# A change to a kernel

A Trainium2 kernel in raw Bass. Each change is traced through the code before it is run; then its result is given, and at the end why.

## The inputs

From the reference program:

~~~python
D_MODEL = 1024
BATCH = 1
SEQ = 512
DEPTH = 1
DEC_BATCH = 1
DEC_SEQ = 1024
PAST_LEN = 128
GRID_W = 64
N_Q_HEADS = 16
N_KV_HEADS = 4
HEAD_DIM = 64
Q_BLOCK = 128
ROPE_THETA = 10000.0
AXIS_DIM = HEAD_DIM // 2
Q_WIDTH = N_Q_HEADS * HEAD_DIM
KV_WIDTH = N_KV_HEADS * HEAD_DIM
SSM_WIDTH = 512
SSM_GROUP = 16
N_SSM_GROUPS = SSM_WIDTH // SSM_GROUP
SSM_STATE = 64
N_DIRECTIONS = 2
STEP_MIN = 1e-3
STEP_MAX = 1e-1
D_FF = 4 * D_MODEL
EPS = 1e-6
IN_WIDTH = Q_WIDTH + 2 * KV_WIDTH + SSM_WIDTH + 2 * D_MODEL
SPLIT_POINTS = (
    Q_WIDTH,
    Q_WIDTH + KV_WIDTH,
    Q_WIDTH + 2 * KV_WIDTH,
    Q_WIDTH + 2 * KV_WIDTH + SSM_WIDTH,
    Q_WIDTH + 2 * KV_WIDTH + SSM_WIDTH + D_MODEL,
)
kernel_name = "hybrid_gated_s5_axial_gqa_encoder"
_drawn_inputs = setup_inputs
def setup_inputs(seed: int = 0) -> dict:
    key = jax.random.key(seed)
    ks = jax.random.split(key, 24)
    f32 = jnp.float32
    def normal(k, shape, scale):
        return jax.random.normal(k, shape, f32) * scale
    n_idx = jnp.arange(SSM_STATE, dtype=f32)
    lam_shape = (DEPTH, N_DIRECTIONS, N_SSM_GROUPS, SSM_STATE)
    return {
        "x_prompt": jax.random.normal(ks[0], (BATCH, SEQ, D_MODEL), f32),
        "x_sample": jax.random.normal(ks[1], (DEC_BATCH, DEC_SEQ, D_MODEL), f32),
        "norm_mix": 1.0 + normal(ks[2], (DEPTH, D_MODEL), 0.02),
        "w_in": normal(ks[3], (DEPTH, D_MODEL, IN_WIDTH), D_MODEL ** -0.5),
        "q_norm": 1.0 + normal(ks[4], (DEPTH, HEAD_DIM), 0.02),
        "k_norm": 1.0 + normal(ks[5], (DEPTH, HEAD_DIM), 0.02),
        "w_attn_proj": normal(ks[6], (DEPTH, Q_WIDTH, D_MODEL), Q_WIDTH ** -0.5),
        "ssm_lambda_re": -0.5 + normal(ks[7], lam_shape, 0.01),
        "ssm_lambda_im": math.pi * n_idx + normal(ks[8], lam_shape, 0.01),
        "ssm_log_step": jax.random.uniform(ks[9], (DEPTH, N_DIRECTIONS, N_SSM_GROUPS), f32,
                                           math.log(STEP_MIN), math.log(STEP_MAX)),
        "ssm_b_re": normal(ks[10], (DEPTH, N_DIRECTIONS, N_SSM_GROUPS, SSM_STATE, SSM_GROUP), SSM_GROUP ** -0.5),
        "ssm_b_im": normal(ks[11], (DEPTH, N_DIRECTIONS, N_SSM_GROUPS, SSM_STATE, SSM_GROUP), SSM_GROUP ** -0.5),
        "ssm_c_re": normal(ks[12], (DEPTH, N_DIRECTIONS, N_SSM_GROUPS, SSM_GROUP, SSM_STATE), SSM_STATE ** -0.5),
        "ssm_c_im": normal(ks[13], (DEPTH, N_DIRECTIONS, N_SSM_GROUPS, SSM_GROUP, SSM_STATE), SSM_STATE ** -0.5),
        "ssm_d": normal(ks[14], (DEPTH, SSM_WIDTH), 1.0),
        "w_glu_a": normal(ks[15], (DEPTH, SSM_WIDTH, D_MODEL), SSM_WIDTH ** -0.5),
        "w_glu_b": normal(ks[16], (DEPTH, SSM_WIDTH, D_MODEL), SSM_WIDTH ** -0.5),
        "w_out": normal(ks[17], (DEPTH, D_MODEL, D_MODEL), D_MODEL ** -0.5),
        "norm_mlp": 1.0 + normal(ks[18], (DEPTH, D_MODEL), 0.02),
        "w_ff1": normal(ks[19], (DEPTH, D_MODEL, D_FF), D_MODEL ** -0.5),
        "w_ff2": normal(ks[20], (DEPTH, D_FF, D_MODEL), D_FF ** -0.5),
    }
def setup_inputs(seed=0):
    import zlib
    import numpy as np
    out = dict(_drawn_inputs(seed))
    spreads = {}
    factors = {'norm_mix': 8.0, 'q_norm': 8.0, 'k_norm': 8.0, 'ssm_lambda_re': 8.0, 'norm_mlp': 3.251}
    for name, (base, spread) in spreads.items():
        noise = np.random.default_rng([zlib.crc32(name.encode()), seed]).standard_normal(out[name].shape)
        drawn = base * np.exp(spread * noise) if base else spread * noise
        out[name] = __import__('jax').numpy.asarray(drawn.astype(out[name].dtype))
    for name, factor in factors.items():
        out[name] = (out[name] * factor).astype(out[name].dtype)
    return out
~~~

## The kernel

This version passes the check below. Parts that the changes do not touch are left out, as marked.

~~~python
import math
from contextlib import ExitStack
import numpy as np
import concourse.bass as bass
from concourse import mybir
ALU = mybir.AluOpType
ACT = mybir.ActivationFunctionType
AX = mybir.AxisListType
F32 = mybir.dt.float32
F32R = mybir.dt.float32r
P = 128
D_MODEL = 1024
D_FF = 4096
HEAD = 64
NQ, NKV = 16, 4
LEN_A, LEN_B = 512, 1024
TOK = LEN_A + LEN_B
BLK = 512
# ... lines 19 to 24 left out
GROUPS, GC, STATE = 32, 16, 64
# ... lines 26 to 28 left out
def f32(ap):
    return ap.bitcast(F32)
def alone(eng, turn):
    eng.sem_inc(turn, 1)
# ... lines 33 to 39 left out
NCH = CH_A + CH_B
# ... lines 41 to 46 left out
class Stores:
    def __init__(self, nc, ctx):
        sem = lambda name: ctx.enter_context(nc.semaphore(name))
# ... lines 50 to 55 left out
        self.o = [ctx.enter_context(nc.sbuf_tensor(f"a_o{s}", [HEAD, BLK], F32)) for s in range(2)]
# ... lines 57 to 80 left out
def project(nc, st, sh, x_t, w_in, gain, ones_d, qk_gain, head_mean_d, tables_d, lam_d, step_d, b_d, c_d, d_d,
            sign_d, ident_d, proj, roped):
    with ExitStack() as ctx:
        sb = lambda name, shape, dt=F32: ctx.enter_context(nc.sbuf_tensor(name, shape, dt))
        sem = lambda name: ctx.enter_context(nc.semaphore(name))
        x_hi, x_lo, rs, w_raw, w_hi, w_lo, stage = sh.x_hi, sh.x_lo, sh.rs, sh.w_raw, sh.w_hi, sh.w_lo, st.stage
        sq = sb("p1_sq", [P, 2, BLK])
# ... lines 88 to 101 left out
        G = GROUPS
# ... lines 103 to 111 left out
        unit = sb("s_unit", [P, 4, 2, G])
# ... lines 113 to 117 left out
        acc = ctx.enter_context(nc.psum_tensor("p1_acc", [P, 6, BLK], F32))
# ... lines 119 to 164 left out
        def all_pairs(eng, pair):
            pair(0, False, True)
            pair(1, True, True)
            with eng.Fori(2, QK_PAIRS) as i:
                pair(i, True, True)
            pair(QK_PAIRS, True, False)
            with eng.Fori(QK_PAIRS + 1, PAIRS_) as i:
# ... lines 172 to 189 left out
        with nc.Block() as block:
            @block.sync
            def _(sp):
# ... lines 193 to 225 left out
                def place(i, k):
                    t = k + 6 if k < 0 else k
                    head = 4 * i + (2 * (t // NBLK) - (4 if k < 0 else 0))
                    return bass.ds(head * HEAD, P), cols(t % NBLK)
# ... lines 230 to 258 left out
            def _(act):
                act.preload_act_table_set(LN_EXP)
                act.sem_inc(hln_done, 1)
                act.wait_ge(gain_in, 16)
                act.wait_ge(eps_set, 2)
                def high(s, count):
                    act.wait_ge(w_in_s[s], count)
                    act.activation(w_hi[s][:], w_raw[s][:], ACT.Copy).then_inc(whi_ready, 1)
# ... lines 267 to 298 left out
                def pair(i, behind, own):
                    first = is_first(i)
                    if behind and not own:
# ... lines 302 to 304 left out
                        act.activation(unit[:, 0, 1], ang[:, 0], ACT.Sin).then_inc(polar_ready, 1)
                        act.activation(unit[:, 0, 0], ang[:, 1], ACT.Sin, scale=-1.0,
                                       bias=half_pi[:, 0:1]).then_inc(polar_ready, 1)
                    for r in range(6):
# ... lines 309 to 328 left out
                        if has(i, k, behind, own):
# ... lines 330 to 332 left out
                            act.activation(r_hi[:, k % 2], qn[:, k % 2], ACT.Copy).then_inc(hi_ready, 1)
# ... lines 334 to 338 left out
            def _(pool):
# ... lines 340 to 368 left out
                def cmul(out, a, b, t):
# ... lines 370 to 373 left out
                    tt(out[0], t[0], t[1], ALU.subtract)
# ... lines 375 to 382 left out
                for i in range(2):
                    tt(lb[i], unit[:, 0, i], mag[:], ALU.mult)
# ... lines 385 to 387 left out
                for i in range(3):
                    cmul(both(unit[:, i + 1]), both(unit[:, i]), both(unit[:, i]), T4)
                pool.wait_ge(cc_in, 16)
                link(pool.tensor_copy(turn[:, 0, 0], unit[:, 3, 0]))
                tt(turn[:, 0, 1], unit[:, 3, 1], sign[:, 0:1].broadcast_to([P, G]), ALU.mult)
                for j in range(6):
                    cmul(both(turn[:, j + 1]), both(turn[:, j]), both(turn[:, j]), T4)
                tt(T4[0], lb[0], one[0], ALU.subtract)
# ... lines 396 to 400 left out
                tt(fac[:, 1], T4[1], T4[2], ALU.subtract)
                for i in range(2):
                    tt(fac[:, i], fac[:, i], lam_sq[:], ALU.mult)
                e8 = unit[:, 3]
# ... lines 405 to 409 left out
                tt(wf[:, 1], T4[0], T4[1], ALU.subtract)
# ... lines 411 to 416 left out
                for out, a, f in ((sh.bbar, bb_in, f2), (sh.bw, sh.bbar, w2)):
                    for i, (x_, y_, op) in enumerate(((0, 1, ALU.subtract), (1, 0, ALU.add))):
# ... lines 419 to 422 left out
            def _(dve):
                dve.memset(eps[:], EPS).then_inc(eps_set, 1)
                dve.memset(half_pi[:], math.pi / 2).then_inc(eps_set, 1)
                dve.sem_inc(evicted, 6)
                def low(s, count):
                    dve.wait_ge(whi_ready, count)
                    dve.tensor_tensor(w_lo[s][:], w_raw[s][:], f32(w_hi[s][:]),
                                      ALU.subtract).then_inc(wlo_ready, 1)
                dve.wait_ge(gain_in, 16)
                def split(b, k):
                    dve.wait_ge(xhi_ready, b * KD + k + 1)
                    dve.scalar_tensor_tensor(x_lo[:, b, k], x_tile(b, k), g[:, k:k + 1],
                                             f32(x_hi[:, b, k]), ALU.mult,
                                             ALU.subtract).then_inc(xlo_ready, 1)
# ... lines 437 to 452 left out
                def low_half(i, k):
# ... lines 454 to 457 left out
                    dve.tensor_tensor(r_lo[:, k % 2], qn[:, k % 2], f32(r_hi[:, k % 2]),
                                      ALU.subtract).then_inc(lo_ready, 1)
# ... lines 460 to 530 left out
            def _(pe):
# ... lines 532 to 549 left out
                def pair(i, behind, own):
                    first = is_first(i)
                    for r in range(6):
# ... lines 553 to 557 left out
                        for k in range(KD):
                            if first and s == 0:
                                pe.wait_ge(xlo_ready, KD * b + k + 1)
                            mm = three_products(pe, acc[:, r], w_hi[s][:, k], w_lo[s][:, k],
                                                x_hi[:, b, k], x_lo[:, b, k], k == 0, k == KD - 1)
                        mm.then_inc(summed, 1)
# ... lines 564 to 574 left out
def gates_and_states(nc, st, sh, w_in, proj, mix):
    with ExitStack() as ctx:
        sb = lambda name, shape, dt=F32: ctx.enter_context(nc.sbuf_tensor(name, shape, dt))
        sem = lambda name: ctx.enter_context(nc.semaphore(name))
# ... lines 579 to 602 left out
        ps = ctx.enter_context(nc.psum_tensor("s_ps", [P, 8, BLK], F32))
        S_BANK, Y_BANK, G_BANK = 0, 4, 6
# ... lines 605 to 634 left out
        def all_batches(eng, batch):
            with eng.Fori(0, BATCHES - 1) as b:
                batch(b, True)
            batch(BATCHES - 1, False)
        with nc.Block() as block:
            @block.sync
            def _(sp):
# ... lines 642 to 650 left out
                sp.sem_inc(y_out, 16)
                for c in range(NBLK):
                    sp.sem_inc(stored[c], 16)
# ... lines 654 to 685 left out
            def _(act):
                act.preload_act_table(ACT.Gelu_apprx_tanh)
                act.sem_inc(whi_ready, 2)
                act.sem_inc(evicted, 2)
                for s in range(2):
                    act.wait_ge(st.u_v[s], 16 * (GA_T - QK_T) // 2)
                act.sem_inc(y_ready, 1)
                def batch(b, more):
                    def evict(r):
                        act.wait_ge(summed, GB * b + (r + 1))
                        act.wait_ge(stored[r % NBLK], 32 * b + 16 * (r // NBLK) + 16)
                        act.activation(stage[:, cols(r % NBLK)], ps[:, G_BANK + r % 2],
                                       ACT.Copy).then_inc(evicted, 1)
                    def high(s):
                        act.wait_ge(w_in_s[s], 16 * b + 16)
                        act.activation(w_hi[s][:], w_raw[s][:], ACT.Copy).then_inc(whi_ready, 1)
                    evict(0)
                    for i in range(2):
                        act.wait_ge(t_done, 2 * b + (i + 1))
                        act.activation(in_w[:, i], ps[:, S_BANK + i].rearrange("p (g c) -> p g c", g=BATCH),
                                       ACT.Copy).then_inc(t_read, 1)
# ... lines 707 to 714 left out
                    act.activation(y.rearrange("p (b g) k -> p b g k", b=2),
                                   ps[:, Y_BANK:Y_BANK + 2, 0:2 * NCH].rearrange("p b (g k) -> p b g k", g=2),
# ... lines 717 to 722 left out
            def _(pool):
                pool.sem_inc(wlo_ready, 2)
                def rotations(b):
# ... lines 726 to 736 left out
                    for j in range(7):
# ... lines 738 to 742 left out
                        link(pool.tensor_tensor(re[:, :, n:2 * n], a, c, ALU.subtract))
# ... lines 744 to 748 left out
                    pool.sem_inc(rot_ready, 1)
# ... lines 750 to 758 left out
                    pool.sem_inc(decay_ready, 1)
                    assert n_link[0] == G_LINKS, n_link
                def batch(b, more):
# ... lines 762 to 765 left out
                    def low(s):
                        pool.wait_ge(whi_ready, 2 * b + (s + 3))
                        pool.tensor_tensor(w_lo[s][:], w_raw[s][:], f32(w_hi[s][:]),
                                           ALU.subtract).then_inc(wlo_ready, 1)
# ... lines 770 to 783 left out
            def _(dve):
                def batch(b):
# ... lines 786 to 805 left out
                    tt(in_t[:, 0], wide[0], wide[1], ALU.subtract)
# ... lines 807 to 813 left out
                    tt(out_w[:, 0], wide[0], wide[1], ALU.subtract)
                    tt(wide[0], power(p_lag, 0), chan(sh.cc, 1), ALU.mult)
                    tt(wide[1], power(p_lag, 1), chan(sh.cc, 0), ALU.mult)
                    dve.scalar_tensor_tensor(out_w[:, 1], wide[0], -1.0, wide[1], ALU.mult,
                                             ALU.subtract).then_inc(out_ready, 1)
                    dve.wait_ge(out_ready, b + 1)
                    s_re, s_im = ps[:, S_BANK:S_BANK + BATCH, 0:NCH], ps[:, S_BANK:S_BANK + BATCH, NCH:2 * NCH]
# ... lines 821 to 828 left out
                    tt(gin[1], gin[1], gt[1], ALU.subtract)
                    view = lambda bank: ps[0:GC, bank].rearrange("p (g l c) -> p g l c", g=BATCH, l=8)
# ... lines 831 to 850 left out
                    tt(gin[0], gt[0], gt[1], ALU.subtract)
# ... lines 852 to 859 left out
            def _(pe):
                pe.sem_inc(y_done, 1)
                flat = lambda t: t.rearrange("p l c -> p (l c)")
                def gate(b, r):
# ... lines 864 to 868 left out
                    for k in range(KD):
                        mm = three_products(pe, ps[:, G_BANK + r % 2], w_hi[s][:, k], w_lo[s][:, k],
                                            sh.x_hi[:, c, k], sh.x_lo[:, c, k], k == 0, k == KD - 1)
                    mm.then_inc(summed, 1)
                with pe.Fori(0, BATCHES) as b:
                    gate(b, 0)
                    pe.wait_ge(in_ready, b + 1)
                    for x in range(2):
                        for j in range(BATCH):
                            mm = pe.transpose(ps[:, S_BANK + x, j * P:(j + 1) * P], flat(in_t[:, x, j]), sh.ident[:])
                        mm.then_inc(t_done, 1)
                    gate(b, 1)
                    pe.wait_ge(t_read, 2 * b + 2)
                    pe.wait_ge(u_in, 16 * 2 * CHUNK * b + 16 * 2 * CHUNK)
                    for j in range(BATCH):
                        for x in range(2):
                            mm = pe.matmul(ps[:, S_BANK + j, x * NCH:(x + 1) * NCH], in_w[:, x, j], u[:, j],
                                           start=True, stop=True)
                    mm.then_inc(s_done, 1)
                    pe.wait_ge(out_ready, b + 1)
                    pe.wait_ge(y_ready, b + 1)
                    alone(pe, pe_turn)
                    for d, rows in enumerate((slice(0, 64), slice(64, 128))):
                        for j in range(BATCH):
                            for x in range(2):
                                mm = pe.matmul(ps[0:GC, Y_BANK + d, j * P:(j + 1) * P], bbar_b[rows, x, j],
                                               flat(out_w[rows, x, j]), start=(x == 0), stop=(x == 1))
                    mm.then_inc(r_done, 1)
                    for r in (2, 3, 4):
                        gate(b, r)
                    pe.wait_ge(local_in, 16 * CHUNK * b + 16 * CHUNK)
                    pe.wait_ge(h_ready, b + 1)
                    for j in range(BATCH):
                        out = ps[:, Y_BANK + j // 2, (j % 2) * NCH:(j % 2 + 1) * NCH]
                        pe.matmul(out, local[:, j], u[:, j], start=True, stop=False)
                        pe.matmul(out, flat(out_w[:, 0, j]), groups(gin[0])[:, j], start=False, stop=False)
                        mm = pe.matmul(out, flat(out_w[:, 1, j]), groups(gin[1])[:, j], start=False, stop=True)
                    mm.then_inc(y_done, 1)
                    gate(b, 5)
QKP = 4
LAG = 3
def attention(nc, st, roped, proj, ident_d, mix):
    with ExitStack() as ctx:
        sb = lambda name, shape, dt=F32: ctx.enter_context(nc.sbuf_tensor(name, shape, dt))
        sem = lambda name: ctx.enter_context(nc.semaphore(name))
        k1 = sb("a_k1", [P, NKV, TOK], F32R)
        k2 = sb("a_k2", [P, NKV, TOK], F32R)
        KT = TOK // P
        v1 = sb("a_v1", [P, KT, NKV, P], F32R)
        v2 = sb("a_v2", [P, KT, NKV, P], F32R)
        v_raw = sb("a_vraw", [P, 2, TOK])
        ident = sb("a_ident", [P, P])
        q1 = [sb(f"a_q1{s}", [P, BLK], F32R) for s in range(NKV)]
        q2 = [sb(f"a_q2{s}", [P, BLK], F32R) for s in range(NKV)]
        nmax = [sb(f"a_nmax{s}", [P, BLK // P], F32R) for s in range(NKV)]
        p32 = [sb(f"a_p32{s}", [P, BLK]) for s in range(QKP)]
        p_hi = [sb(f"a_phi{s}", [P, BLK], F32R) for s in range(QKP)]
        p_lo = [sb(f"a_plo{s}", [P, BLK], F32R) for s in range(QKP)]
        den = [sb(f"a_den{s}", [HEAD, BLK]) for s in range(2)]
        o = st.o
        ps = ctx.enter_context(nc.psum_tensor("a_ps", [P, 8, BLK], F32))
        ST_BANK, O_BANK, MX_BANK = 0, 2, 4
        V_BANKS = 4
        k_first_in = [sem(f"a_k_first_in{s}") for s in range(2)]
        k_in = [sem(f"a_k_in{s}") for s in range(2)]
        v_in = sem("a_v_in")
        ones_set = sem("a_ones_set")
        q_in = [sem(f"a_q_in{s}") for s in range(NKV)]
        nmax_in = [sem(f"a_nmax_in{s}") for s in range(NKV)]
        stored = st.attention
        v_turned = sem("a_v_turned")
        v1_ready = sem("a_v1_ready")
        v2_ready = sem("a_v2_ready")
        max_mm = sem("a_max_mm")
# ... lines 943 to 950 stand in the diff
        normed = sem("a_normed")
        class Seq:
            def __init__(self, u0, s0, n, iters, kt0, blk0):
                self.u0, self.s0, self.n, self.iters, self.kt0, self.blk0 = u0, s0, n, iters, kt0, blk0
        A = Seq(0, 0, LEN_A // P, 4, 0, 0)
        B = Seq(16, 16 * A.n, LEN_B // P, 8, LEN_A // P, 1)
        SEQS = (A, B)
        STEPS = B.s0 + 32 * B.n
        def for_iterations(eng, sq, body):
            body(0, False)
            with eng.Fori(1, sq.iters - 1) as it:
                body(it, False)
            body(sq.iters - 1, True)
        LN_STEP, RDEN_STEP, SCALE_STEP = LAG, LAG + 1, LAG + 2
        def due(sq, off, it, kv, kt):
            d, at = divmod(off, sq.n)
# ... lines 967 to 972 stand in the diff
            if not (last and kv >= 2):
                return sq
            return B if sq is A else None
        with nc.Block() as block:
            @block.sync
            def _(sp):
                def load_k(l, dst, rows, tok, done):
                    sp.dma_start(f32(dst[rows:rows + HEAD, :, tok]),
                                 roped[l, NQ:NQ + NKV, :, tok].rearrange("h d n -> d h n")).then_inc(done, 16)
                def load_q(kv, head, blk):
                    tok = bass.ds(blk * BLK, BLK)
                    hi, lo = roped[0][head][:, tok], roped[1][head][:, tok]
                    sp.dma_start(f32(q1[kv][0:HEAD]), hi).then_inc(q_in[kv], 16)
                    sp.dma_start(f32(q1[kv][HEAD:P]), lo).then_inc(q_in[kv], 16)
                    sp.dma_start(f32(q2[kv][0:HEAD]), hi).then_inc(q_in[kv], 16)
# ... lines 988 to 997 stand in the diff
                toks = (slice(0, LEN_A), slice(LEN_A, TOK))
                load_k(0, k1, 0, toks[0], k_first_in[0])
                load_k(0, k1, HEAD, toks[0], k_first_in[0])
                load_q(0, 0, 0)
                load_q(1, 4, 0)
                load_k(1, k2, 0, toks[0], k_in[0])
                sp.dma_start(ident[:], ident_d).then_inc(v_in, 16)
                sp.dma_start(v_raw[:], proj[V_T:V_T + 2].rearrange("t p n -> p t n")).then_inc(v_in, 16)
                for kv in range(2, NKV):
                    load_q(kv, 4 * kv, 0)
                for sq in SEQS:
                    if sq is A:
                        for kv in range(2):
                            place_max(sq, 0, kv)
                        load_k(0, k1, 0, toks[1], k_first_in[1])
                        load_k(0, k1, HEAD, toks[1], k_first_in[1])
                        load_k(1, k2, 0, toks[1], k_in[1])
                    n_blk = sq.iters // 4
                    for bi in range(n_blk):
                        blk = sq.blk0 + bi
                        def iteration(g, first_g, last_g):
                            it = g + 4 * bi
                            last = last_g and bi == n_blk - 1
                            for kv in range(NKV):
                                u = sq.u0 + it * 4 + kv
                                if next_seq(sq, last, kv):
                                    place_max(sq, it if kv < 2 else it + 1, (kv + 2) % 4)
                                sp.wait_ge(scored, sq.s0 + sq.n * (it * 4 + kv + 1))
                                if not last_g:
                                    load_q(kv, g + (4 * kv + 1), blk)
                                elif blk + 1 < NBLK:
                                    load_q(kv, 4 * kv, blk + 1)
                                if kv:
                                    store(u - 1, kv - 1, g + 4 * (kv - 1), blk)
                                elif not first_g:
                                    store(u - 1, NKV - 1, g + (4 * (NKV - 1) - 1), blk)
                                elif bi:
                                    store(u - 1, NKV - 1, NQ - 1, blk - 1)
                        iteration(0, True, False)
                        with sp.Fori(1, 3) as g:
                            iteration(g, False, False)
                        iteration(3, False, True)
                    store(sq.u0 + 4 * sq.iters - 1, NKV - 1, NQ - 1, sq.blk0 + n_blk - 1)
                sp.wait_ge(st.y, 16 * 2 * CHUNK * (GROUPS // BATCH) + 16)
                for c in range(NBLK):
                    sp.wait_ge(st.gates[c], 16 * (2 * KD) + 16)
                for s in range(2):
                    sp.wait_ge(stored[s], 16 * (NQ // 2))
            @block.gpsimd
            def _(pool):
                for n, (part, value) in enumerate(((v1[:, :, :, HEAD:P], 1.0), (v2[:, :, :, HEAD:P], 0.0),
# ... lines 1049 to 1061 stand in the diff
                act.sem_inc(exp_done, 2)
                act.wait_ge(ones_set, 3)
                for i in range(6):
                    t, c = divmod(i, 3)
                    act.wait_ge(v_turned, i + 1)
                    act.activation(v1[:, 4 * c:4 * c + 4, 2 * t:2 * t + 2, 0:HEAD],
                                   ps[:, i % V_BANKS].rearrange("p (c h d) -> p c h d", c=4, h=2),
                                   ACT.Copy).then_inc(v1_ready, 1)
                def ln_sums(u, s):
                    act.wait_ge(normed, u + 1)
                    act.activation(den[s][:], ps[HEAD:P, O_BANK + s], ACT.Ln).then_inc(ln_done, 1)
                def exp_sums(u, s):
                    act.wait_ge(ln_done, u + 1)
                    act.activation(den[s][:], den[s][:], ACT.Exp, scale=-1.0).then_inc(rden_done, 1)
                for sq in SEQS:
                    def iteration(it, last):
                        for kv in range(NKV):
# ... lines 1079 to 1087 stand in the diff
                                    ln_sums(it * 4 + (sq.u0 + kv - d), (kv + d) % 2)
                                d = due(sq, RDEN_STEP, it, kv, kt)
                                if d:
                                    exp_sums(it * 4 + (sq.u0 + kv - d), (kv + d) % 2)
                    for_iterations(act, sq, iteration)
                    last_unit = sq.u0 + 4 * sq.iters - 1
                    for d in left_over(sq, RDEN_STEP):
                        if d in left_over(sq, LN_STEP):
                            act.wait_ge(pv_done, sq.s0 + 4 * sq.iters * sq.n + QKP)
                            ln_sums(last_unit - d, (1 + d) % 2)
                        exp_sums(last_unit - d, (1 + d) % 2)
            @block.vector
# ... lines 1100 to 1105 stand in the diff
                        src = ps[:, MX_BANK + j]
                    else:
                        src = ps[:, MX_BANK + 2 * (j % 2):MX_BANK + 2 * (j % 2) + 2]
                    dve.tensor_reduce(nmax[s][:, j:j + 1], src, AX.X if sq is A else AX.XY, ALU.max,
                                      negate=True).then_inc(max_found, 1)
                def scale_out(u, s):
                    dve.wait_ge(rden_done, u + 1)
                    half = (u - s) * 8
                    dve.wait_ge(stored[s], half)
                    dve.tensor_tensor(o[s][:], ps[0:HEAD, O_BANK + s], den[s][:],
                                      ALU.mult).then_inc(normed, 1)
                for sq in SEQS:
                    if sq is A:
                        for kv in range(2):
                            for j in range(4):
                                find_max(sq, sq.u0 + kv, kv, j)
                        for i in range(6):
                            t, c = divmod(i, 3)
                            dve.wait_ge(v1_ready, i + 1)
                            dve.tensor_tensor(v2[:, 4 * c:4 * c + 4, 2 * t:2 * t + 2, 0:HEAD],
                                              ps[:, i % V_BANKS].rearrange("p (c h d) -> p c h d", c=4, h=2),
                                              f32(v1[:, 4 * c:4 * c + 4, 2 * t:2 * t + 2, 0:HEAD]),
                                              ALU.subtract).then_inc(v2_ready, 1)
                    def iteration(it, last):
# ... lines 1130 to 1138 stand in the diff
                                ahead = next_seq(sq, last, kv)
                                if ahead:
                                    per = sq.n // 4
                                    if kt % per == per - 1:
                                        find_max(ahead, it * 4 + (sq.u0 + kv + 2), (kv + 2) % 4, kt // per)
                    for_iterations(dve, sq, iteration)
                    for d in left_over(sq, SCALE_STEP):
                        scale_out(sq.u0 + 4 * sq.iters - 1 - d, (1 + d) % 2)
            @block.tensor
            def _(pe):
                pe.sem_inc(pv_done, QKP)
                def max_part(sq, u, s, kt):
                    per = sq.n // 4
                    j, half = divmod(kt, per)
                    if half == 0:
# ... lines 1154 to 1165 stand in the diff
                    first, last = kt == 0, kt == sq.n - 1
                    pe.matmul(out, v1[:, tile, s], p_hi[kt % QKP][:], start=first, stop=False)
                    pe.matmul(out, v2[:, tile, s], p_hi[kt % QKP][:], start=False, stop=False)
                    pe.matmul(out, v1[:, tile, s], p_lo[kt % QKP][:], start=False,
                              stop=last).then_inc(pv_done, 1)
                for n, sq in enumerate(SEQS):
                    if sq is A:
                        pe.wait_ge(k_first_in[n], 32)
                        for kv in range(2):
                            pe.wait_ge(q_in[kv], 48)
                            for kt in range(sq.n):
                                max_part(sq, kv, kv, kt)
                        pe.wait_ge(v_in, 32)
                        for i in range(6):
                            half, c = divmod(i, 3)
                            if i >= V_BANKS:
                                pe.wait_ge(v2_ready, i - V_BANKS + 1)
                            for j in range(4):
                                kt = 4 * c + j
                                mm = pe.transpose(ps[:, i % V_BANKS, j * P:(j + 1) * P],
                                                  v_raw[:, half, kt * P:(kt + 1) * P], ident[:])
                            mm.then_inc(v_turned, 1)
                        pe.wait_ge(ones_set, 3)
                        pe.wait_ge(v2_ready, 6)
                    pe.wait_ge(k_in[n], 16)
                    def iteration(it, last):
                        for kv in range(NKV):
                            unit = it * 4 + (sq.u0 + kv)
                            ahead, s_ahead = unit + 2, (kv + 2) % 4
                            sq_ahead = next_seq(sq, last, kv)
                            n_of = lambda k: it + (sq.u0 // 4 + 1 + (1 if k >= NKV else 0))
                            pe.wait_ge(nmax_in[kv], n_of(kv) * 64)
                            pe.wait_ge(q_in[kv], n_of(kv) * 48)
                            if sq_ahead is not sq and sq_ahead:
                                pe.wait_ge(k_first_in[1], 32)
                            if sq_ahead:
                                pe.wait_ge(q_in[s_ahead], n_of(kv + 2) * 48)
                            for kt in range(sq.n):
                                step = it * (4 * sq.n) + (sq.s0 + kv * sq.n + kt)
                                tile = sq.kt0 + kt
                                pe.wait_ge(exp_done, step + 1)
                                out = ps[:, ST_BANK + kt % 2]
                                keys = slice(tile * P, (tile + 1) * P)
                                pe.matmul(out, k1[:, kv, keys], q1[kv][:], start=True, stop=False)
                                pe.matmul(out, k2[0:HEAD + 1, kv, keys], q2[kv][0:HEAD + 1], start=False,
                                          stop=True).then_inc(scored, 1)
                                if sq_ahead:
# ... lines 1213 to 1224 stand in the diff
def tail(nc, st, mix, proj, x_t, w_tail, gain, ones_d, y_t):
    with ExitStack() as ctx:
        sb = lambda name, shape, dt=F32: ctx.enter_context(nc.sbuf_tensor(name, shape, dt))
        sem = lambda name: ctx.enter_context(nc.semaphore(name))
        h_hi = sb("t_hhi", [P, KD, BLK], F32R)
        h_lo = sb("t_hlo", [P, KD, BLK], F32R)
        y_hi = sb("t_yhi", [P, 4, BLK], F32R)
        y_lo = sb("t_ylo", [P, 4, BLK], F32R)
        a_hi = [sb(f"t_ahi{s}", [P, QUART, BLK], F32R) for s in range(2)]
        a_lo = [sb(f"t_alo{s}", [P, QUART, BLK], F32R) for s in range(2)]
        x1 = sb("t_x1", [P, KD, BLK])
        w_raw = [sb(f"t_wraw{s}", [P, KD, P]) for s in range(2)]
        w_hi = [sb(f"t_whi{s}", [P, KD, P], F32R) for s in range(2)]
        w_lo = [sb(f"t_wlo{s}", [P, KD, P], F32R) for s in range(2)]
        g_raw = [sb(f"t_graw{s}", [P, 2, BLK]) for s in range(2)]
        sg = [sb(f"t_sg{s}", [P, 2, BLK]) for s in range(2)]
        sgb = [sb(f"t_sgb{s}", [P, BLK]) for s in range(2)]
        ta = [sb(f"t_ta{s}", [P, BLK]) for s in range(2)]
        tb = [sb(f"t_tb{s}", [P, BLK]) for s in range(2)]
        tc = [sb(f"t_tc{s}", [P, BLK]) for s in range(2)]
        rs = sb("t_rs", [P, BLK])
        gn = sb("t_gain", [P, KD])
        eps = sb("t_eps", [P, 1])
        ones = sb("t_ones", [P, P])
        ps = ctx.enter_context(nc.psum_tensor("t_ps", [P, 8, BLK], F32))
        A_BANK, G_BANK, O_BANK, F1_BANK, F2_BANK, MEAN = 0, 2, 6, 0, 2, 4
        const_in = sem("t_const_in")
        eps_set = sem("t_eps_set")
        act_turn = sp_turn = st.turn
        w_in_s = [sem(f"t_w_in{s}") for s in range(2)]
        mix_in = [sem(f"t_mix_in{s}") for s in range(2)]
        g_in = [sem(f"t_g_in{s}") for s in range(2)]
        first_in = [sem(f"t_first_in{c}") for c in range(6)]
        x1_in = sem("t_x1_in")
        y_out = sem("t_y_out")
        mixhi_ready = sem("t_mixhi_ready")
        mixlo_ready = sem("t_mixlo_ready")
        whi_ready = sem("t_whi_ready")
        wlo_ready = sem("t_wlo_ready")
        summed = sem("t_summed")
        sg_ready = sem("t_sg_ready")
        sgb_ready = sem("t_sgb_ready")
        merge_step = sem("t_merge_step")
        merged32 = sem("t_merged32")
        mhi_ready = sem("t_mhi_ready")
        mlo_ready = sem("t_mlo_ready")
        x1_ready = sem("t_x1_ready")
        hhi_ready = sem("t_hhi_ready")
        hlo_ready = sem("t_hlo_ready")
        sq_ready = sem("t_sq_ready")
        sq_step = sem("t_sq_step")
        mean_done = sem("t_mean_done")
        ln_done = sem("t_ln_done")
        rs_ready = sem("t_rs_ready")
        relu_ready = sem("t_relu_ready")
        t_ready = sem("t_t_ready")
        tsq_ready = sem("t_tsq_ready")
        ahi_ready = sem("t_ahi_ready")
        alo_ready = sem("t_alo_ready")
        f2_added = sem("t_f2_added")
        S1, S2 = 0, 2 * KD
        MLP = S2 + KD
        SECT = [(kind, q, MLP + QUART * n) for n, (kind, q) in enumerate(MLP_ORDER)]
        PAIRS = QUART // 2
        N_MIX = 6
# ... lines 1290 to 1297 left out
        def all_blocks(eng, one_block):
            with eng.Fori(0, NBLK - 1) as b:
# ... lines 1300 to 1302 left out
        with nc.Block() as block:
            @block.sync
            def _(sp):
# ... lines 1306 to 1310 left out
                sp.sem_inc(y_out, 16)
# ... lines 1312 to 1381 left out
            def _(pool):
                pool.sem_inc(wlo_ready, 2)
                with pool.Fori(0, NBLK * TAIL_T // 2 + 1) as i:
                    for s in range(2):
                        pool.wait_ge(whi_ready, 2 * i + (s + 1))
                        pool.wait_ge(w_in_s[s], 16 * i + 16)
                        pool.tensor_tensor(w_lo[s][:], w_raw[s][:], f32(w_hi[s][:]),
                                           ALU.subtract).then_inc(wlo_ready, 1)
            @block.scalar
            def _(act):
                act.preload_act_table(ACT.Sigmoid)
                act.sem_inc(relu_ready, 2)
                for sem_ in (sg_ready, mhi_ready, ahi_ready):
                    act.sem_inc(sem_, 1)
                def w_high(b, j, s):
                    act.wait_ge(w_in_s[s], b * (8 * TAIL_T) + (j - s) * 8 + 16)
                    act.wait_ge(summed, b * TAIL_T + j + 1)
                    act.activation(w_hi[s][:], w_raw[s][:], ACT.Copy).then_inc(whi_ready, 1)
                w_high(0, 0, 0)
                for c in range(N_MIX):
                    act.wait_ge(first_in[c], 16)
                    act.activation(chunk(c)[1], first_place(c), ACT.Copy).then_inc(mixhi_ready, 1)
# ... lines 1404 to 1407 left out
                def one_block(b, more_blocks):
                    act.preload_act_table(ACT.Sigmoid)
                    with act.Fori(0, KD // 2) as i:
                        for s in range(2):
# ... lines 1412 to 1417 left out
                            act.activation(sgb[s][:], ps[:, G_BANK + 2 * s + 1],
# ... lines 1419 to 1422 left out
                            act.activation(a_hi[0][:, m], tc[s][:], ACT.Copy).then_inc(mhi_ready, 1)
# ... lines 1424 to 1435 left out
                    for kind, q, j0 in SECT:
                        def pair(i, first=False):
                            for s in range(2):
                                j = 2 * i + (j0 + s)
                                f = 2 * i + (QUART * q + s)
                                if kind == "f1":
                                    act.wait_ge(summed, b * TAIL_T + j + 3)
                                    act.wait_ge(tsq_ready, b * (4 * QUART) + f + 1)
                                    act.activation(ta[s][:], ps[:, F1_BANK + s],
                                                   ACT.Relu).then_inc(relu_ready, 1)
                                w_high(b, j + 2, s)
                                if kind == "f1":
                                    if first and s == 0:
                                        act.wait_ge(mean_done, b + 1)
                                        act.activation(rs[:], ps[:, MEAN], ACT.Ln,
# ... lines 1451 to 1462 left out
                        elif more_blocks and (kind, q) in PREFETCH:
                            for i in range(PAIRS):
                                pair(i)
                                c = PREFETCH[kind, q] + i
                                if c < N_MIX:
                                    act.wait_ge(summed, b * TAIL_T + H_FREE + 2)
                                    act.wait_ge(mix_in[c % 2], b * 48 + (c // 2 + 1) * 16)
                                    act.activation(chunk(c)[1], g_raw[c % 2][:], ACT.Copy).then_inc(mixhi_ready, 1)
# ... lines 1471 to 1475 left out
            def _(dve):
                dve.memset(eps[:], EPS).then_inc(eps_set, 1)
                for s_ in (x1_ready, alo_ready, f2_added, sq_step):
                    dve.sem_inc(s_, 2)
                dve.sem_inc(merge_step, 6)
                for s_ in (merged32, mlo_ready, tsq_ready):
                    dve.sem_inc(s_, 1)
                def mix_low(b, c, src):
                    _, hi, lo = chunk(c)
                    dve.wait_ge(mixhi_ready, b * N_MIX + c + 1)
                    dve.tensor_tensor(lo, src, f32(hi), ALU.subtract).then_inc(mixlo_ready, 1)
# ... lines 1487 to 1489 left out
                def one_block(b, more_blocks):
                    with dve.Fori(0, KD // 2) as i:
                        for s in range(2):
                            mm = b * KD + 2 * i + s
                            dve.wait_ge(mhi_ready, mm + 1)
                            dve.wait_ge(mlo_ready, mm + 1)
                            dve.wait_ge(sgb_ready, mm + 1)
                            dve.tensor_tensor(tb[s][:], ps[:, G_BANK + 2 * s], sgb[s][:],
                                              ALU.mult).then_inc(merge_step, 1)
                            dve.wait_ge(sg_ready, mm + 2)
                            dve.wait_ge(merge_step, mm * 3 + 7)
                            dve.tensor_tensor(tb[s][:], tb[s][:], sg[s][:, 1], ALU.mult).then_inc(merge_step, 1)
                            dve.wait_ge(summed, b * TAIL_T + 4 * i + (2 * s + 4))
                            dve.tensor_tensor(ta[s][:], ps[:, A_BANK + s], sg[s][:, 0],
                                              ALU.mult).then_inc(merge_step, 1)
                            dve.wait_ge(merge_step, mm * 3 + 9)
                            dve.tensor_tensor(tc[s][:], ta[s][:], tb[s][:], ALU.add).then_inc(merged32, 1)
                            dve.wait_ge(mhi_ready, mm + 2)
                            dve.tensor_tensor(a_lo[0][:, 2 * i + s], tc[s][:], f32(a_hi[0][:, 2 * i + s]),
                                              ALU.subtract).then_inc(mlo_ready, 1)
                    dve.memset(rs[:], 0.0).then_inc(sq_step, 1)
                    with dve.Fori(0, KD // 2) as i:
                        for s in range(2):
# ... lines 1513 to 1515 left out
                            dve.tensor_tensor(x1[:, m], ps[:, O_BANK + s], x1[:, m],
                                              ALU.add).then_inc(x1_ready, 1)
                            dve.wait_ge(hhi_ready, b * KD + m + 1)
                            dve.scalar_tensor_tensor(h_lo[:, m], x1[:, m], gn[:, bass.ds(m, 1)],
                                                     f32(h_hi[:, m]), ALU.mult,
                                                     ALU.subtract).then_inc(hlo_ready, 1)
# ... lines 1522 to 1524 left out
                    for kind, q, j0 in SECT:
                        def pair(i):
                            for s in range(2):
                                n = 2 * i + s
                                f = b * (4 * QUART) + 2 * i + (QUART * q + s)
                                if kind == "f1":
# ... lines 1531 to 1541 left out
                                    dve.tensor_tensor(a_lo[q % 2][:, n], tc[s][:], f32(a_hi[q % 2][:, n]),
                                                      ALU.subtract).then_inc(alo_ready, 1)
                                else:
# ... lines 1545 to 1547 left out
                                    dve.tensor_tensor(x1[:, n], ps[:, F2_BANK + s], x1[:, n],
# ... lines 1549 to 1560 left out
            def _(pe):
                pe.sem_inc(summed, 2)
# ... lines 1563 to 1565 left out
                def product(bank, s, x_hi, x_lo, k0=0, n=KD, each=None, done=True):
                    for k in range(n):
                        if each:
                            each(k)
                        mm = three_products(pe, ps[:, bank], w_hi[s][:, k0 + k], w_lo[s][:, k0 + k],
                                            x_hi[:, k], x_lo[:, k], k == 0, k == n - 1)
                    if done:
                        mm.then_inc(summed, 1)
                def mean_square(b):
                    pe.wait_ge(const_in, 32)
                    pe.wait_ge(sq_step, (b + 1) * (KD + 1) + 2)
                    pe.matmul(ps[:, MEAN], ones[:], rs[:], start=True, stop=True).then_inc(mean_done, 1)
# ... lines 1578 to 1621 left out
def encoder_layer(nc, ap, y_t):
    scratch = lambda name, shape: nc.dram_tensor(name, shape, F32).ap()
    proj = scratch("proj_scratch", [PROJ_T, P, TOK])
    roped = scratch("roped_scratch", [2, NQ + NKV, HEAD, TOK])
    mix = scratch("mix_scratch", [12, P, TOK])
    with ExitStack() as sems:
# ... lines 1628 to 1634 left out
        attention(nc, st, roped, proj, ap["identity"],
                  mix[0:8].rearrange("t p n -> (t p) n").rearrange("(h d) n -> h d n", d=HEAD))
# ... lines 1637 to 1649 left out
def rope_tables():
    axis = HEAD // 2
# ... lines 1652 to 1661 left out
def layouts(v):
# ... lines 1663 to 1667 left out
    return {
# ... lines 1669 to 1681 left out
        "head_mean": lay(np.kron(np.eye(2), np.full((HEAD, HEAD), 1.0 / HEAD)).astype(np.float32)),
# ... lines 1683 to 1701 left out
~~~

## The check

Each version is built for the chip and then run in the instruction-level simulator with its race detector on. The run must end, and the outputs must be finite and agree with the reference within bounds. A version can fail by a data race, a semaphore race, a deadlock, NaN or inf, wrong values, a read of memory that it has not written, or a refusal by the build. The simulator fills memory that was never written with NaN and refuses most reads of bytes that still belong to an earlier tile. The race detector takes semaphore waits and drains, with what follows from them, as order. Queue order serves between TensorE's matmuls and transposes, except in the row-tile case below; on another engine it does not order a compute instruction's write after an earlier compute instruction's read, whatever the distance. It also counts as data races, when nothing orders them, two engines on one PSUM bank and 32-partition quadrant, reads included; two matmuls from different row tiles of one tiling mode into one bank and quadrant; and two Pool instructions in which different Q7 cores both read or both write the same 16 partitions, the cores being counted from each operand's start partition. A wait on an engine's compute instruction covers its earlier compute instructions. Most reads of SBUF or PSUM bytes last written under another tensor's name are refused, padding included.

## Change 1, to the kernel above

~~~diff
--- before.py
+++ after.py
@@ -943,8 +943,8 @@
         max_found = sem("a_max_found")
         scored = sem("a_scored")
         exp_done = sem("a_exp_done")
-        phi_done = sem("a_phi_done")
-        plo_done = sem("a_plo_done")
+        phi_dve, phi_act = sem("a_phi_dve"), sem("a_phi_act")
+        plo_dve, plo_pool = sem("a_plo_dve"), sem("a_plo_pool")
         pv_done = sem("a_pv_done")
         ln_done = sem("a_ln_done")
         rden_done = sem("a_rden_done")
@@ -967,6 +967,13 @@
             if at != kt or (isinstance(it, int) and it == 0 and kv - 1 - d < 0):
                 return None
             return 1 + d
+        def four(sq, it, kv, kt):
+            return it * sq.n + (sq.s0 + kv * sq.n + kt) // QKP
+        def wait_plo(eng, quad, s, back):
+            if s == 1:
+                eng.wait_ge(plo_dve, quad + (1 if back else 2))
+            else:
+                eng.wait_ge(plo_pool, 3 * quad + ((0, None, 1, 2)[s] + (1 if back else 4)))
         def left_over(sq, off):
             return range(off // sq.n, -1, -1)
         def next_seq(sq, last, kv):
@@ -988,10 +995,9 @@
                 def place_max(sq, it, kv):
                     u = sq.u0 + it * 4 + kv
                     s = kv
-                    for j in range(BLK // P):
-                        sp.wait_ge(max_found, 4 * u + (3 + j))
-                        sp.dma_start(f32(q2[s][HEAD:HEAD + 1, j * P:(j + 1) * P]),
-                                     f32(nmax[s][:, j:j + 1])).then_inc(nmax_in[s], 16)
+                    sp.wait_ge(max_found, 4 * u + (2 + BLK // P))
+                    sp.dma_start(f32(q2[s][HEAD:HEAD + 1]).rearrange("o (p j) -> o p j", p=P),
+                                 f32(nmax[s][:])).then_inc(nmax_in[s], 16)
                 def store(u, kv, head, blk):
                     sp.wait_ge(normed, u + 3)
                     sp.dma_start(mix[head][:, bass.ds(blk * BLK, BLK)], o[kv % 2][:]).then_inc(stored[kv % 2], 16)
@@ -1049,13 +1055,13 @@
                                                    (k2[HEAD:HEAD + 1], 1.0))):
                     pool.memset(f32(part), value).then_inc(ones_set, 1)
                     pool.wait_ge(ones_set, n + 1)
-                pool.sem_inc(plo_done, QKP)
+                pool.sem_inc(plo_pool, 3)
                 with pool.Fori(0, STEPS // QKP) as i:
-                    for s in range(QKP):
-                        pool.wait_ge(phi_done, QKP * i + (s + 1))
+                    for s, phi_done, n in ((0, phi_dve, 1), (2, phi_dve, 2), (3, phi_act, 2)):
+                        pool.wait_ge(phi_done, 2 * i + n)
                         pool.wait_ge(pv_done, QKP * i + (s + 1))
                         pool.tensor_tensor(p_lo[s][:], p32[s][:], f32(p_hi[s][:]),
-                                           ALU.subtract).then_inc(plo_done, 1)
+                                           ALU.subtract).then_inc(plo_pool, 1)
             @block.scalar
             def _(act):
                 act.preload_act_table_set(LN_EXP)
@@ -1079,9 +1085,14 @@
                             for kt in range(sq.n):
                                 step = it * (4 * sq.n) + (sq.s0 + kv * sq.n + kt)
                                 act.wait_ge(scored, step + 1)
-                                act.wait_ge(plo_done, step + 1)
+                                wait_plo(act, four(sq, it, kv, kt), kt % QKP, True)
                                 act.activation(p32[kt % QKP][:], ps[:, ST_BANK + kt % 2], ACT.Exp,
                                                scale=HEAD ** -0.5).then_inc(exp_done, 1)
+                                if kt % 2:
+                                    act.wait_ge(exp_done, step + 3)
+                                    act.wait_ge(pv_done, step + 1)
+                                    act.activation(p_hi[kt % QKP][:], p32[kt % QKP][:],
+                                                   ACT.Copy).then_inc(phi_act, 1)
                                 d = due(sq, LN_STEP, it, kv, kt)
                                 if d:
                                     act.wait_ge(pv_done, step + (1 + QKP - LAG))
@@ -1100,6 +1111,7 @@
             def _(dve):
                 dve.sem_inc(max_found, 2)
                 dve.sem_inc(normed, 2)
+                dve.sem_inc(plo_dve, 1)
                 def find_max(sq, u, s, j):
                     dve.wait_ge(max_mm, 4 * u + (j + 1))
                     if sq is A:
@@ -1130,9 +1142,15 @@
                         for kv in range(NKV):
                             for kt in range(sq.n):
                                 step = it * (4 * sq.n) + (sq.s0 + kv * sq.n + kt)
-                                dve.wait_ge(exp_done, step + 3)
-                                dve.wait_ge(pv_done, step + 1)
-                                dve.tensor_copy(p_hi[kt % QKP][:], p32[kt % QKP][:]).then_inc(phi_done, 1)
+                                if kt % QKP == 2:
+                                    dve.wait_ge(phi_act, 2 * four(sq, it, kv, kt) + 1)
+                                    dve.wait_ge(pv_done, step)
+                                    dve.tensor_tensor(p_lo[1][:], p32[1][:], f32(p_hi[1][:]),
+                                                      ALU.subtract).then_inc(plo_dve, 1)
+                                if kt % 2 == 0:
+                                    dve.wait_ge(exp_done, step + 3)
+                                    dve.wait_ge(pv_done, step + 1)
+                                    dve.tensor_copy(p_hi[kt % QKP][:], p32[kt % QKP][:]).then_inc(phi_dve, 1)
                                 d = due(sq, SCALE_STEP, it, kv, kt)
                                 if d:
                                     scale_out(it * 4 + (sq.u0 + kv - d), (kv + d) % 2)
@@ -1154,12 +1172,12 @@
                         pe.wait_ge(max_found, 4 * u + (j + 1))
                     bank = MX_BANK + (j if sq is A else 2 * (j % 2) + half)
                     key0 = (sq.kt0 + 4 * half) * P
-                    mm = pe.matmul(ps[:, bank], q1[s][:, j * P:(j + 1) * P],
+                    mm = pe.matmul(ps[:, bank], q1[s][:].rearrange("d (p j) -> d j p", p=P)[:, j],
                                    k1[:, s, key0:key0 + BLK], start=True, stop=True)
                     if half == per - 1:
                         mm.then_inc(max_mm, 1)
-                def output(sq, unit, s, kt, step):
-                    pe.wait_ge(plo_done, step + 1 + QKP)
+                def output(sq, unit, s, kt, step, quad):
+                    wait_plo(pe, quad, kt % QKP, False)
                     if kt == 0:
                         pe.wait_ge(normed, unit + 1)
                     out, tile = ps[:, O_BANK + s % 2], sq.kt0 + kt
@@ -1213,12 +1231,14 @@
                                     for part in range(sq_ahead.n // sq.n):
                                         max_part(sq_ahead, ahead, s_ahead, kt * (sq_ahead.n // sq.n) + part)
                                 if kt >= LAG:
-                                    output(sq, unit, kv, kt - LAG, step - LAG)
+                                    output(sq, unit, kv, kt - LAG, step - LAG, four(sq, it, kv, kt - LAG))
                                 elif not (isinstance(it, int) and it == 0 and kv == 0):
-                                    output(sq, unit - 1, (kv + 3) % 4, kt - LAG + sq.n, step - LAG)
+                                    output(sq, unit - 1, (kv + 3) % 4, kt - LAG + sq.n, step - LAG,
+                                           four(sq, it, kv, kt - LAG))
                     for_iterations(pe, sq, iteration)
                     for kt in range(sq.n - LAG, sq.n):
-                        output(sq, sq.u0 + 4 * sq.iters - 1, 3, kt, sq.s0 + (4 * sq.iters - 1) * sq.n + kt)
+                        output(sq, sq.u0 + 4 * sq.iters - 1, 3, kt, sq.s0 + (4 * sq.iters - 1) * sq.n + kt,
+                               four(sq, sq.iters - 1, 3, kt))
 TAIL_T = 2 * KD + KD + 2 * (D_FF // P)
 QUART = 8
 MLP_ORDER = [("f1", 0), ("f1", 1), ("f2", 0), ("f1", 2), ("f2", 1), ("f1", 3), ("f2", 2), ("f2", 3)]
~~~

### Trace

1. The diff, hunk by hunk.
- 943: `phi_done` and `plo_done` become `phi_dve`, `phi_act`, `plo_dve`, `plo_pool`.
- 967: new helpers `four` and `wait_plo` compute the quad index and wait on the low-half counters.
- 988: `place_max` goes from four DMAs per unit to one, from `nmax[s]` into row 64 of `q2[s]`, incrementing `nmax_in[s]`.
- 1049: Pool makes `p_lo[0]`, `p_lo[2]`, `p_lo[3]` only.
- 1079: ACT waits through `wait_plo` and writes `p_hi` for odd kt.
- 1100: DVE primes `plo_dve` with 1.
- 1130: DVE makes `p_lo[1]` at kt % 4 == 2 and copies `p_hi` for even kt.
- 1154: the stationary operand of `max_part` becomes a stride-4 column view; `output` gains `quad`.
- 1213: the callers of `output` pass `four(...)`.

2. Are any old names left? `phi_done` survives as a loop variable in Pool. `plo_done` is replaced in Pool, ACT and `output`. No printed use of the old semaphores remains.

3. Does `four` equal step // 4? In A, it=2, kv=3, kt=1: step is 32+12+1 = 45, quad 11; `four` gives 8 + 13//4 = 11. In B, s0=64, it=7, kv=3, kt=7: step is 224+64+24+7 = 319, quad 79; `four` gives 56 + 95//4 = 79. With a negative kt, A at it=1, kv=0, kt−LAG=−3: step 13, quad 3; `four` gives 4 + (−3)//4 = 3. It agrees. The slot passed there is kt−LAG+n = 1, and 13 % 4 = 1.

4. Are the low-half thresholds right? `plo_pool` starts at 3 and gains 3 per quad in the order s=0,2,3. After s=2 of quad 0 it is 5; the PE wait is 0+1+4 = 5. For ACT going back at quad 1, s=3: 3+2+1 = 6, which is the value after quad 0's s=3. `plo_dve` starts at 1; after quad 0 it is 2, and PE waits 0+2. ACT at quad 1 waits 2. All exact.

5. Are the high-half waits right? In quad i, `phi_dve` passes 2i+1 (s=0) and 2i+2 (s=2), while `phi_act` passes 2i+1 (s=1) and 2i+2 (s=3). Pool waits for 2i+1, 2i+2 and, on `phi_act`, 2i+2. DVE waits for `phi_act` at 2·quad+1. `pv_done` starts at 4, so step−4 is finished at step+1. For `p_lo[1]`, made at step k for k−1, the wait is `pv_done` at k, also exact. ACT's read of its own `p32` is held by `act.wait_ge(exp_done, step + 3)`, since priming was 2.

6. Can ACT overwrite `p32` or `p_hi` early? `wait_plo(..., True)` covers the reader of step−4, which itself followed the high copy. `p_hi` additionally waits for `pv_done` at step+1. No overlap is visible.

7. Could the new ACT and DVE order form a cycle? ACT at odd k waits for output(k−4), which PE issues in trip k−1, before score k. DVE at k needs only high(k−1). PE's output(k−1) comes in trip k+2. These dependencies all point backwards.

8. Does the strided maximum match the placement? Column p of view j is query 4p+j, so `nmax[p, j]` holds the maximum for query 4p+j. The destination `(p j)` at p,j is element 4p+j. The layouts match, and a stationary column step of 4 keeps its partitions in dim 0. The destination row's 512 elements equal 128×4. The DMA uses one source partition dimension and unit inner steps.

9. Does the single wait in `place_max` cover four maxima? `max_found` is primed with 2 and reaches 4u+6 after j=3 of unit u. The new wait is 4u+2+4 = 4u+6. Correct.

10. Who consumes `nmax_in`? PE in `iteration` has `pe.wait_ge(nmax_in[kv], n_of(kv) * 64)`. For A, it=0, kv=0, `n_of(0)` is 0+(0+1+0) = 1, so the wait is 64. The old `place_max` issued four DMAs of 16, giving 64. The new one issues one DMA with `.then_inc(nmax_in[s], 16)`, giving 16.

11. Was that wait altered anywhere in the diff? The hunks on either side are 1154 to 1165 and 1213 to 1224, both shifted by +18 lines, so nothing between them changed. The wait stays at 64. The only printed increment of `nmax_in` is in `place_max`.

12. Can further calls lift the count? SP calls `place_max(A,0,0)` and `place_max(A,0,1)`, so slots 0 and 1 each reach 16. In the block loop at it=0, kv=0, it calls `place_max` for slot 2, whose `max_found` wait is 4·2+6 = 14. Only eight maxima exist then (2+8 = 10). The maxima of unit 2 come from `max_part` inside PE's first iteration, which lies behind the wait for 64. SP stops at 14, PE stops at 64, ACT at `scored` ≥ 1, DVE at `exp_done` ≥ 3, and Pool at `phi_dve` ≥ 1. Nobody can advance, and the count never passes 16 in slot 0.

13. Could something else fail before this? The preparatory maxima and the V transposes keep their waits, and the new DMA reads `nmax` after all four writes. The row it writes is first read behind the blocked wait. No earlier race or unwritten read appears.

14. Weighing: the new semaphore arithmetic for high and low halves holds, and so does the permuted query order. The retained threshold of 64 against a supply of 16 is met on every schedule at the first attention score. The expected outcome is a hang, with PE waiting on `a_nmax_in0`. A builder objection to the reshaped DMA or strided weights is only a small possibility.

Verdict before the run: it deadlocks (chance of passing: 2 in 100).

### Result

The version deadlocked.

~~~text
DeadlockException: Deadlock detected!
simulate(): machine quiescent with 5 timeline(s) still parked — deadlock:
  Core 0: DVE waits for ACT, ACT waits for PE, PE waits for SP, SP waits for DVE.
  The program has branches, so an instruction said to be still to come may never run.
  Core 0: DVE is stuck at I-5772 (EventSemaphore, just before kernel.py:1153): a_exp_done (Sem206) is 2 and must be >= 3. ACT I-4714 (Activation, kernel.py:1089) would add 1, but comes 1 instruction after I-4713, where ACT is stuck; 143 more instructions would add to it.
  Core 0: ACT is stuck at I-4713 (EventSemaphore, just before kernel.py:1089): a_scored (Sem205) is 0 and must be >= 1. PE I-6682 (Matmult, kernel.py:1228) would add 1, but comes 3 instructions after I-6679, where PE is stuck; 143 more instructions would add to it.
  Core 0: PE is stuck at I-6679 (EventSemaphore, just before kernel.py:1227): a_nmax_in0 (Sem196) is 16 and must be >= 64. SP I-4006 (DMACopy, kernel.py:999) would add 16, but comes 9 instructions after I-3992, where SP is stuck; 7 more instructions would add to it.
  Core 0: SP is stuck at I-3992 (DMACopy, kernel.py:999): a_max_found (Sem204) is 10 and must be >= 14. DVE I-5775 (TensorReduce, kernel.py:1121) would add 1, but comes 2 instructions after I-5772, where DVE is stuck; 87 more instructions would add to it.
  Core 0: PL is stuck at I-14813 (FusedRegOps, just before kernel.py:1063): a_phi_dve (Sem207) is 0 and must be >= 1. DVE I-5773 (TensorCopy, kernel.py:1153) would add 1, but comes 1 instruction after I-5772, where DVE is stuck; 71 more instructions would add to it.
~~~

## Trying a fix

Steps 10 to 12 already found this fault: `a_nmax_in0` is 16 and PE needs 64, while SP is stuck on `a_max_found` at 10 of 14. The single DMA in `place_max` supplies 16 per unit, so PE's threshold must count 16; q_in's 48 still matches three of its DMAs per load.

~~~diff
--- before.py
+++ after.py
@@ -1213,5 +1213,5 @@
                             sq_ahead = next_seq(sq, last, kv)
                             n_of = lambda k: it + (sq.u0 // 4 + 1 + (1 if k >= NKV else 0))
-                            pe.wait_ge(nmax_in[kv], n_of(kv) * 64)
+                            pe.wait_ge(nmax_in[kv], n_of(kv) * 16)
                             pe.wait_ge(q_in[kv], n_of(kv) * 48)
                             if sq_ahead is not sq and sq_ahead:
~~~

Each unit adds exactly 16 to its slot, and `n_of(kv)` counts the units of that slot, through sequence B too. The next DMA of a slot follows PE's wait through `max_mm` and `max_found`, so neither the count nor the reuse of `nmax` should race. The run now enters the main loop for the first time, where the split high and low halves could still hide a race or a cycle; their thresholds appear exact, so passing is likely. Chance of passing: 88 in 100.

The patched version passed the check.

The pass confirms that a threshold of 16 per unit ends the hang and that no race or wrong value follows in the simulator; the patched version was not run on a chip. The patch cures the fault and gives up no overlap and no part of the change. The forecast's "now enters the main loop for the first time" is false: SP and PE were already parked inside their first `iteration`.

## Why change 1 failed

The deciding rule comes from the code's arithmetic: a wait's threshold must include what the transfer that it guards adds, and must not exceed what can be added to the semaphore before the wait has passed. The Trainium skill's DMA page agrees that a transfer counts 16. Before the change, four DMAs per unit made the factor 64 right. A chip would hang too, since no further increment of `a_nmax_in0` can come before PE passes its wait, and the skill's page on debugging hangs names unsatisfiable semaphore waits as a cause; no chip run was made.

The trace in hindsight. The trace's forecast was right, and steps 10 to 12 decided it.

Step 7 has false words: "DVE at k needs only high(k−1)". At even kt DVE also waits for `exp_done` at step + 3 and `pv_done` at step + 1, and its loop holds `scale_out` and `find_max` waits; in the ring DVE is in fact stuck on `exp_done`.

The patched version's pass supports in the simulator, for the change as a whole, what steps 4 to 8 conclude about the split counters, the new high and low order, the strided stationary view and the reshaped placement DMA. The first run had already ended step 14's doubt about a builder refusal, since that version was built and reached the simulator.

To carry over. When several DMAs that increment one semaphore are merged into one, recompute the threshold of every wait on that semaphore, including waits in lines the diff does not touch, and compare supply with demand for the first trip and for later ones.
